# A change to a kernel

A Trainium2 kernel in raw Bass. Each change is traced through the code before it is run; then its result is given, and at the end why.

## The inputs

From the reference program:

~~~python
D_MODEL = 1024
BATCH = 1
SEQ = 1024
DEPTH = 2
CONV_WIDTH = D_MODEL // 2
CONV_HEADS = 8
CONV_K = 3
POOL_WIDTH = D_MODEL // 2
POOL_WINDOWS = (2, 4, 8, 16)
POOL_GROUPS = len(POOL_WINDOWS)
POOL_GROUP_DIM = POOL_WIDTH // POOL_GROUPS
MIX_WIDTH = CONV_WIDTH + POOL_WIDTH
IN_COLS = 4 * CONV_WIDTH + 2 * POOL_WIDTH
NORM_EPS = 1e-6
DEPTH_2 = 1
CHUNK = 64
Q_BLOCK = 128
GMLP_BLOCK = 128
A_GROUPS = 4
A_GDIM = 64
A_WIDTH = A_GROUPS * A_GDIM
B_HEADS = 4
B_QK_DIM = 64
B_V_DIM = 2 * B_QK_DIM
B_WIDTH = B_HEADS * B_V_DIM
C_HEADS = 4
C_HEAD_DIM = 64
C_WIDTH = C_HEADS * C_HEAD_DIM
IDX_HEADS = 8
IDX_DIM = 32
TOPK_MAX = 256
MIX_WIDTH_2 = A_WIDTH + B_WIDTH + C_WIDTH
FFN_HIDDEN = -(-8 * D_MODEL // (3 * 256)) * 256
OFF_A_U = 0
OFF_A_V = OFF_A_U + A_WIDTH
OFF_B_Q = OFF_A_V + A_WIDTH
OFF_B_K = OFF_B_Q + B_HEADS * 2 * B_QK_DIM
OFF_B_V = OFF_B_K + B_HEADS * 2 * B_QK_DIM
OFF_C_Q = OFF_B_V + B_WIDTH
OFF_C_K = OFF_C_Q + C_WIDTH
OFF_C_V = OFF_C_K + C_WIDTH
def setup_inputs(seed=0):
    out = dict(first_inputs(seed))
    for name, value in second_inputs(seed + 1).items():
        if name != "x":
            out[name + "_2"] = value
    return out
def setup_inputs(seed=0):
    import zlib
    import numpy as np
    out = dict(_drawn_inputs(seed))
    spreads = {}
    factors = {'gmlp_b_s_2': 3.404,
     'gmlp_ln_g_2': 7.49,
     'gmlp_ln_b_2': 37.571,
     'lam_q1_2': 4.993,
     'lam_k1_2': 3.666,
     'lam_k2_2': 3.278,
     'diff_subln_g_2': 5.303,
     'ln1_b_2': 2.675,
     'ln2_b_2': 2.84}
    for name, (base, spread) in spreads.items():
        noise = np.random.default_rng([zlib.crc32(name.encode()), seed]).standard_normal(out[name].shape)
        drawn = base * np.exp(spread * noise) if base else spread * noise
        out[name] = jnp.asarray(drawn.astype(out[name].dtype))
    for name, factor in factors.items():
        out[name] = (out[name] * factor).astype(out[name].dtype)
    return out
~~~

## The kernel

This version passes the check below. Parts that the changes do not touch are left out, as marked.

~~~python
import math
from contextlib import ExitStack, contextmanager
import concourse.bass as bass
from concourse import mybir
FP32 = mybir.dt.float32
FP32R = mybir.dt.float32r
INT32 = mybir.dt.int32
BF16 = mybir.dt.bfloat16
ALU = mybir.AluOpType
ACT = mybir.ActivationFunctionType
AX = mybir.AxisListType
P = 128
D = 1024
T = 1024
KT = D // P
TT = T // P
HALF = 512
# ... lines 18 to 24 left out
P1_ROLES = 6
SPLIT = 4
# ... lines 27 to 31 left out
AG, AD = 4, 64
# ... lines 33 to 53 left out
FG = 6
GROUPS = [FB % FG] + [FG] * (FB // FG)
F_AT = [sum(GROUPS[:g]) for g in range(len(GROUPS))]
# ... lines 57 to 71 left out
N_UNITS = 14
# ... lines 73 to 76 left out
UNIT_COLS = [P * n for n in range(2)] + [OFF_B_Q + P * n for n in range(8)] + [OFF_C_Q + P * n for n in range(4)]
# ... lines 78 to 96 left out
    def did(self, instruction):
        instruction.then_inc(self.sem, 1)
        self.n += 1
        self.eng.wait_ge(self.sem, self.n + self.off)
# ... lines 101 to 116 left out
def build(nc, x, c, w_ada, b_ada, g_pre, w_in, w_conv, w_pool, pool_scale, w_out, g_post,
# ... lines 118 to 127 left out
    with ExitStack() as ctx:
# ... lines 129 to 132 left out
        with ExitStack() as inner:
            act_hi = inner.enter_context(nc.sbuf_tensor("act_hi", [P, KT, T], FP32R))
            act_lo = inner.enter_context(nc.sbuf_tensor("act_lo", [P, KT, T], FP32R))
# ... lines 136 to 139 left out
        ones = sb("ones", [P, P])
# ... lines 141 to 156 left out
        with over() as t:
            w_raw = [t(f"w_raw{s}", [P, KT, P]) for s in range(2)]
            w_hi = [t(f"w_hi{s}", [P, KT, P], FP32R) for s in range(2)]
            w_lo = [t(f"w_lo{s}", [P, KT, P], FP32R) for s in range(2)]
# ... lines 161 to 186 left out
        with over() as t:
            t("under_vw_hi", [P, (TT + 2 + S_VW) * T + N_SEL * P])
            vw_hi = t("vw_hi", [P, KT, HALF], FP32R)
            vw_raw = t("vw_raw", [P, KT, HALF])
# ... lines 191 to 196 left out
        with over() as t:
            t("under_z", [P, KT, T])
            f_hi = t("f_hi", [P, FG, T], FP32R)
            f_lo = t("f_lo", [P, FG, T], FP32R)
            silu_buf = t("silu_buf", [P, T])
            f_buf = t("f_buf", [P, T])
            sq2 = t("sq2", [P, T])
            sum2 = t("sum2", [P, T])
            rstd2_diag = t("rstd2_diag", [P, T])
# ... lines 206 to 239 left out
        sqs2 = [sq2, silu_buf]
# ... lines 241 to 244 left out
        bank = [ctx.enter_context(nc.psum_tensor(f"pair{i}", [P, T], FP32)) for i in range(4)]
        scale_cols, shift_cols = bank[0][:, 256:256 + KT], bank[3][:, 0:KT]
        raw_loaded = [sem(f"raw_loaded{s}") for s in range(2)]
        hi_ready, lo_ready, unit_done = sem("hi_ready"), sem("lo_ready"), sem("unit_done")
# ... lines 249 to 287 left out
        UL = P1_UNITS + 2 * KT
# ... lines 289 to 291 left out
        U_FFN = U_OUT2 + 2 * KT
        U_GROUP = [U_FFN + sum(2 * n + KT for n in GROUPS[:g]) + (SPLIT if g else 0) for g in range(len(GROUPS))]
# ... lines 294 to 310 left out
        vw_loaded = [sem(f"vw_loaded{n}") for n in range(2)]
        (x_back, z_ready, z_added, mean_mm, xc_ready, sq2_ready, sq2_added, var_mm, ln2_var, ln2_rstd, ln_t,
         acc_init, g_act, f_mul, f_hi_done, f_lo_done, acc_added, lam_loaded) = (sem(n) for n in (
             "x_back", "z_ready", "z_added", "mean_mm", "xc_ready", "sq2_ready", "sq2_added", "var_mm", "ln2_var",
             "ln2_rstd", "ln_t", "acc_init", "g_act", "f_mul", "f_hi_done", "f_lo_done", "acc_added",
# ... lines 316 to 327 left out
        def half(a):
            return slice(a * HALF, (a + 1) * HALF)
        def x_square(k):
            return (u_buf, conv, gate_buf, cu[:, TAPS - 1:])[k // 2][:, half(k % 2)]
        def tiles(a):
# ... lines 333 to 343 stand in the diff
        @block.sync
        def _(sp):
            for t in range(TT):
# ... lines 347 to 349 left out
            def load(u, slot, src):
                sp.wait_ge(hi_ready, 1 + u)
                sp.wait_ge(lo_ready, 1 + u)
                sp.dma_start(w_raw[slot][:], src).then_inc(raw_loaded[slot], 16)
            def load_in(l, u, slot, j, r):
                load(u, slot, w_in_v[l, :, :, bass.ds(ROLE_AT[r] + j * P, P)])
            def load_out(l, n):
                load(l * UL + P1_UNITS + n, n % 2, w_out_v[l, :, :, n % KT * P:(n % KT + 1) * P])
            for l in range(LAYERS):
                for q in range(P1_LOOP):
# ... lines 360 to 365 left out
                    load_in(l, l * UL + q, q % 2, 0, HALF_ORDER[q // P1_ROLES][q % P1_ROLES])
# ... lines 367 to 369 left out
                for n in range(2 * KT):
                    load_out(l, n)
                    if l == LAYERS - 1 and n in (KT + 1, KT + 3):
# ... lines 373 to 375 left out
                        sp.dma_start(vw_raw[:, 4 * s_:4 * s_ + 4, :],
                                     w_in_2v[:, 4 * s_:4 * s_ + 4, OFF_B_V:OFF_B_V + HALF]).then_inc(vw_loaded[s_], 16)
            sp.wait_ge(hi_ready, 1 + U_IDX)
            sp.wait_ge(lo_ready, 1 + U_IDX)
# ... lines 380 to 386 left out
            def unit_load(n):
                u = U_PROJ + n
                sp.wait_ge(hi_ready, 1 + u)
                if n < 2:
                    sp.wait_ge(lo_ready, 1 + u)
                else:
                    sp.wait_ge(pool_lo, n - 1)
                src = w_in_2v[:, :, UNIT_COLS[n]:UNIT_COLS[n] + P] if n < N_UNITS else \
                    w_out_2v[:, :, (n - N_UNITS) % KT * P:((n - N_UNITS) % KT + 1) * P]
                sp.dma_start(w_raw[u % 2][:], src).then_inc(raw_loaded[u % 2], 16)
# ... lines 397 to 399 left out
            for s_ in range(2):
                for at, off, wd in ((0, A_W, A_W), (A_W, OFF_C_V, CH * CD)):
                    sp.dma_start(vw_raw[:, 4 * s_:4 * s_ + 4, at:at + wd], w_in_2v[:, 4 * s_:4 * s_ + 4, off:off + wd])\
                      .then_inc(vw_loaded[s_], 16)
# ... lines 404 to 427 left out
            for g, n in enumerate(GROUPS):
                ug = U_GROUP[g]
                first = 0
                if g == 0:
                    for q in range(2 * SPLIT):
                        load(ug + q, (ug + q) % 2, w_gu(q % SPLIT // 2, q % 2))
                    ug, first = ug + SPLIT, SPLIT // 2
# ... lines 435 to 460 left out
        def _(pool):
# ... lines 462 to 464 left out
            own.did(g.affine_select(out=identity[:], in_=identity[:], compare_op=ALU.not_equal, fill=1.0,
                                    base=0, pattern=[[-1, P]], channel_multiplier=1))
# ... lines 467 to 520 left out
            def unit_lo(n):
                u = U_PROJ + n
                pool.wait_ge(hi_ready, 1 + u + 2)
# ... lines 524 to 527 left out
            for s_ in range(2):
                pool.wait_ge(vw_hi_done, 3 + s_)
                g.tensor_tensor(vw_lo[:, 4 * s_:4 * s_ + 4, :], vw_raw[:, 4 * s_:4 * s_ + 4, :],
                                f32(vw_hi[:, 4 * s_:4 * s_ + 4, :]), ALU.subtract).then_inc(vw_lo_done, 1)
                unit_lo(2 + s_)
            pool.wait_ge(score_added, 4 * len(ROUNDS))
            g.iota(dist_bias[:], pattern=[[-1, T]], base=T - P, channel_multiplier=1,
# ... lines 535 to 540 left out
            def z_sum(a, ks):
                for k in ks:
                    pool.wait_ge(z_ready, a * KT + k + 1)
                    if k == 0:
                        i = g.tensor_copy(sum2[:, half(a)], z[:, k, half(a)])
                    else:
                        pool.wait_ge(z_added, a * (KT - 1) + k)
                        i = g.tensor_tensor(sum2[:, half(a)], sum2[:, half(a)], z[:, k, half(a)], ALU.add)
                    i.then_inc(z_added, 1)
            def sq_sum2(a, ks):
                for k in ks:
                    pool.wait_ge(sq2_ready, a * KT + k + 1)
                    pool.wait_ge(sq2_added, a * (KT - 1) + k - 1)
                    g.tensor_tensor(sum2[:, half(a)], sum2[:, half(a)], sqs2[k % 2][:, half(a)], ALU.add)\
                     .then_inc(sq2_added, 1)
            z_sum(0, range(KT - 1))
# ... lines 557 to 563 stand in the diff
                own.did(g.tensor_scalar(staged(t), staged(t), out_stat(t, NEG_MEAN), out_stat(t, RSTD), ALU.add, ALU.mult))
                own.did(g.tensor_tensor(staged(t), staged(t), g_row[:], ALU.mult))
                g.tensor_tensor(staged(t), staged(t), b_row[:], ALU.add).then_inc(out_pool, 1)
        @block.scalar
        def _(act):
# ... lines 569 to 576 left out
            for k in range(2):
                for i, a in enumerate(((ln1_g, ln1_b), (ln2_g, ln2_b))[k]):
# ... lines 579 to 581 left out
            for i, a in enumerate((lam_q1, lam_k1, lam_q2, lam_k2)):
                act.dma_start(lam_rows[:, i, :], a.broadcast_to([P, BQK])).then_inc(lam_loaded, 16)
            for s_ in (gate_done, p_copied, gp_done, g_act):
                act.sem_inc(s_, 1)
# ... lines 586 to 588 left out
            act.sem_inc(hi_ready, 2)
            for t in range(TT):
                act.wait_ge(x_tile[t], 16)
                A(x_junk[t], yT[:, t, :], ACT.Square, accum_out=rstd_col[:, t:t + 1]).then_inc(x_squared, 1)
# ... lines 593 to 598 left out
            def hi_at(u):
                act.wait_ge(unit_done, 1 + u)
                act.wait_ge(raw_loaded[u % 2], 16 * (u // 2 + 1))
                A(w_hi[u % 2][:], w_raw[u % 2][:], ACT.Copy).then_inc(hi_ready, 1)
            def hi_next(base, j, per, r):
                act.wait_ge(unit_done, 1 + base + per * j + r + 2)
                s_ = (base + r) % 2
                act.wait_ge(raw_loaded[s_], j * (8 * per) + 16 * ((base + r) // 2 + 2))
                A(w_hi[s_][:], w_raw[s_][:], ACT.Copy).then_inc(hi_ready, 1)
# ... lines 608 to 614 left out
            def y_hi(l, a, ks):
                for k in ks:
# ... lines 617 to 622 left out
                    A(act_hi[:, k, half(a)], yT[:, k, half(a)], ACT.Copy).then_inc(s_hi, 1)
# ... lines 624 to 641 left out
            def role(l, j, r, split=False):
                n = CB * l + j
                if r == 0:
                    act.wait_ge(c_used, 1 + n)
                    A(u_buf[:], bank[0][:], ACT.Copy).then_inc(u_copied, 1)
                if r == 3:
                    act.wait_ge(y_conv, 1 + n)
                    A(gate_buf[:], bank[3][:], ACT.Silu).then_inc(gate_done, 1)
                if r == 4:
                    act.wait_ge(mixed, 1 + n)
                    A(wpool_now, wpool_sb[:, bass.ds(CB * l + j, 1), :].rearrange("p a d -> p (a d)"),
                      ACT.Copy).then_inc(wpool_ready, 1)
                    act.wait_ge(pooled, 1 + n)
                    if split:
                        A(p_buf[:, PAD + HALF:], bank[0][:, half(1)], ACT.Copy).then_inc(p_copied, 1)
                    else:
                        A(p_buf[:, PAD:], bank[0][:], ACT.Copy).then_inc(p_copied, 1)
                if r == 5:
                    act.wait_ge(y_pool, 1 + n)
                    if split:
                        act.wait_ge(gp_half, 2 * l + 1)
                        A(gp_buf[:, half(0)], gp_buf[:, half(0)], ACT.Silu).then_inc(gp_half, 1)
                        A(gp_buf[:, half(1)], bank[1][:, half(1)], ACT.Silu).then_inc(gp_done, 1)
                    else:
                        A(gp_buf[:], bank[1][:], ACT.Silu).then_inc(gp_done, 1)
# ... lines 667 to 674 left out
            for r in range(2):
                act.wait_ge(raw_loaded[r], 16)
                A(w_hi[r][:], w_raw[r][:], ACT.Copy).then_inc(hi_ready, 1)
            act.wait_ge(mod_ready, 1)
            in_hi(0, 0, range(KT))
            for l in range(LAYERS):
                base, out0 = l * UL, l * UL + P1_UNITS
# ... lines 682 to 708 left out
                for q, r in enumerate(ROLE_ORDER):
# ... lines 710 to 712 left out
                    role(l, CB - 1, r)
# ... lines 714 to 717 left out
                own.did(A(table[:], ones[:, 0:1], ACT.Sqrt))
# ... lines 719 to 723 left out
                for d in range(KT):
# ... lines 725 to 732 left out
                    if l == 0 and d in (4, 5):
                        in_hi(1, 0, range(4 * (d - 4), 4 * (d - 3)))
                    if l and d in (1, 2):
# ... lines 736 to 744 stand in the diff
                    act.wait_ge(x_kept, 16)
                act.wait_ge(vc_done, t + 1)
                A(bv_nat[:, t, :], bank[0][:, half(t % 2)], ACT.Copy).then_inc(vc_copied, 1)
# ... lines 748 to 754 left out
            def v_hi(g, s_):
                act.wait_ge(vw_loaded[s_], 48)
                act.wait_ge(vc_done, TT)
                A(vw_hi[:, 4 * s_:4 * s_ + 4, :], vw_raw[:, 4 * s_:4 * s_ + 4, :], ACT.Copy).then_inc(vw_hi_done, 1)
            hi_next(U_IDX, 0, 2, 0)
            A(index_tmp, bank[2][0:64, :], ACT.Copy).then_inc(ik_copied, 1)
            for g in range(4):
                A(proj[32 * g:32 * g + 32, S_IK, :], bank[2][0:32, :], ACT.Copy).then_inc(ik_copied, 1)
            hi_next(U_IDX, 0, 2, 1)
            A(proj[:, S_IQ, :], bank[0][:], ACT.Copy).then_inc(iq_copied, 1)
            act.wait_ge(unit_done, 1 + U_IDX + 2 + 2)
            A(proj[:, S_IQ + 1, :], bank[1][:], ACT.Copy).then_inc(iq_copied, 1)
            act.wait_ge(raw_loaded[U_PROJ % 2 ^ 1], 16 * ((U_PROJ + 1) // 2 + 1))
            A(w_hi[(U_PROJ + 1) % 2][:], w_raw[(U_PROJ + 1) % 2][:], ACT.Copy).then_inc(hi_ready, 1)
# ... lines 769 to 784 left out
            def unit_hi(n):
                u = U_PROJ + n
                act.wait_ge(unit_done, 1 + u)
                act.wait_ge(raw_loaded[u % 2], 16 * (u // 2 + 1))
                A(w_hi[u % 2][:], w_raw[u % 2][:], ACT.Copy).then_inc(hi_ready, 1)
# ... lines 790 to 816 left out
            for n in range(2, N_UNITS):
# ... lines 818 to 830 left out
                if n < 6:
                    A(proj[:, UNIT_SLOT[n], :], o, ACT.Copy, scale=BQK ** -0.5 / slope(n - 2)).then_inc(p3_copied, 1)
                elif 10 <= n < 12:
                    A(proj[:, UNIT_SLOT[n], :], o, ACT.Copy, scale=q_scale[:, n - 10:n - 9]).then_inc(p3_copied, 1)
                else:
                    A(proj[:, UNIT_SLOT[n], :], o, ACT.Copy).then_inc(p3_copied, 1)
# ... lines 837 to 847 left out
            def turned(item, k):
# ... lines 849 to 853 left out
                A(probT[g % 2][:, 0:n], bank[2][:, 0:n], ACT.Copy).then_inc(pT_copied, 1)
# ... lines 855 to 859 left out
            for k in range(N_ITEMS):
# ... lines 861 to 864 left out
                if it == BH:
# ... lines 866 to 868 left out
                    A(junk[:], bank[3][:, 0:HALF], ACT.Square).then_inc(ob_sq, 1)
                    A(o_nat(i), bank[3][:, 0:HALF].rearrange("p (a c) -> p a c", a=2), ACT.Copy).then_inc(ob_taken, 1)
                if groups_of(k) == 2:
                    turned(k, 1)
                if i and it == 2:
                    act.wait_ge(cT_done, i)
                    A(act_hi[:, 6:8, (i - 1) * P:i * P], cT_bank, ACT.Copy).then_inc(c_hi, 1)
# ... lines 876 to 878 left out
            own.did(A(table[:], ones[:, 0:1], ACT.Sqrt))
# ... lines 880 to 882 left out
            A(act_hi[:, 6:8, T - P:T], cT_bank, ACT.Copy).then_inc(c_hi, 1)
            def o_turned(a):
                for h in range(BH):
                    act.wait_ge(obT_done, a * BH + h + 1)
                    A(act_hi[:, 2 + h, half(a)], bank[2 + h % 2][:, half(h // 2)], ACT.Identity, scale=sub_gain[:])\
                        .then_inc(s_hi, 1)
# ... lines 889 to 897 stand in the diff
            def x1_hi(a, ks):
                for k in ks:
                    act.wait_ge(ln_t, a * KT + k + 1)
# ... lines 901 to 907 left out
            for d in range(KT):
                hi_at(U_OUT2 + KT + d + 2)
                if d == 0:
                    ln_squares(0, range(4))
                if d == 1:
                    ln_squares(0, range(4, KT))
                if d == 3:
                    ln_sqrt(0)
                if d == 4:
                    x1_hi(0, range(4))
# ... lines 918 to 927 stand in the diff
            def gated(f, f_bank):
                act.wait_ge(f_mul, 1 + f)
                A(silu_buf[:], bank[f_bank][:], ACT.Silu).then_inc(g_act, 1)
            def f_rounded(f, at):
                act.wait_ge(f_mul, 1 + f + 1)
                A(f_hi[:, bass.ds(at, 1), :], f_buf[:].rearrange("p (a t) -> p a t", a=1), ACT.Copy)\
                    .then_inc(f_hi_done, 1)
            for f in range(SPLIT // 2):
                hi_at(U_FFN + SPLIT + 2 * f + 2)
                gated(f, 2 * f)
                hi_at(U_FFN + SPLIT + 2 * f + 3)
                f_rounded(f, f)
            for g, n in enumerate(GROUPS):
                last = g == len(GROUPS) - 1
                ug, first = U_GROUP[g], 0
                if g == 0:
                    ug, first = ug + SPLIT, SPLIT // 2
                act.wait_ge(unit_done, 1 + ug + 2 * first + 1)
                with loop(act, n - first) as j:
                    f = F_AT[g] + first + j
                    hi_next(ug + 2 * first, j, 2, 0)
                    gated(f, 0)
                    hi_next(ug + 2 * first, j, 2, 1)
# ... lines 951 to 958 left out
            def out_take(t):
                act.wait_ge(outT_done, t + 1)
                A(staged(t), bank[t % 2][:], ACT.Copy, accum_out=out_stat(t, SUM_1)).then_inc(out_copied, 1)
            def out_take_first(i):
                act.wait_ge(outT_done, TT // 2 + i + 1)
                t = TT // 2 + i
                A(staged(t)[:, half(0)], bank[i][:, half(0)], ACT.Copy, accum_out=out_stat(t, SUM_1)).then_inc(out_copied, 1)
# ... lines 966 to 1000 left out
        def _(dve):
# ... lines 1002 to 1074 left out
            def lo_at(u):
                dve.wait_ge(hi_ready, 1 + u + 2)
                v.tensor_tensor(w_lo[u % 2][:], w_raw[u % 2][:], f32(w_hi[u % 2][:]), ALU.subtract)\
                    .then_inc(lo_ready, 1)
            def lo_next(base, j, per, r):
                dve.wait_ge(hi_ready, 1 + base + per * j + r + 4)
                s_ = (base + r) % 2
                v.tensor_tensor(w_lo[s_][:], w_raw[s_][:], f32(w_hi[s_][:]), ALU.subtract)\
                    .then_inc(lo_ready, 1)
# ... lines 1084 to 1108 left out
                        v.tensor_tensor(xT[:, k, half(a)], xT[:, k, half(a)], yT[:, k, half(a)], ALU.add)\
                            .then_inc(x_even, 1)
            def x_lo(a, ks):
                for k in ks:
# ... lines 1113 to 1119 stand in the diff
                if r == 1:
                    dve.wait_ge(u_copied, n + 1)
                    v.tensor_tensor(cu[:, TAPS - 1:], bank[1][:], u_buf[:], ALU.mult).then_inc(c_used, 1)
                    dve.wait_ge(c_used, 1 + n + 1)
                    tap = ROW_CONV + l * TAPS * CB
                    own.did(v.tensor_scalar(conv[:], cu[:, 0:T], col(tap), None, ALU.mult))
                    for k in range(1, TAPS):
                        own.did(v.scalar_tensor_tensor(conv[:], cu[:, k:k + T], col(tap + k * CB), conv[:],
                                                       ALU.mult, ALU.add))
                if r == 2:
                    v.tensor_tensor(conv[:], bank[2][:], conv[:], ALU.mult).then_inc(b_used, 1)
                    dve.wait_ge(b_used, n + 1)
                if r == 3:
                    dve.wait_ge(gate_done, 1 + n + 1)
                    v.tensor_tensor(yT[:, bass.ds(j, 1), :].rearrange("p a t -> p (a t)"), conv[:], gate_buf[:],
                                    ALU.mult).then_inc(y_conv, 1)
                if r == 4:
                    dve.wait_ge(p_copied, 1 + n + 1)
                    own.did(v.tensor_tensor(win_a[:, PAD:], p_buf[:, PAD:], p_buf[:, PAD - 1:PAD - 1 + T], ALU.add))
                    src, dst = win_a, win_b
                    for k in range(len(WINDOWS) - 1):
                        s = 2 << k
                        own.did(v.scalar_tensor_tensor(dst[:, PAD:], src[:, PAD - s:PAD - s + T],
# ... lines 1143 to 1148 stand in the diff
                                           ALU.mult, ALU.subtract).then_inc(pooled, 1)
                    dve.wait_ge(pooled, 1 + n + 1)
                if r == 5:
                    dve.wait_ge(gp_done, 1 + n + 1)
                    dve.wait_ge(mixed, 1 + n + 1)
                    v.scalar_tensor_tensor(yT[:, bass.ds(CB + j, 1), :].rearrange("p a t -> p (a t)"), bank[2][:],
                                           col(ROW_PSCALE + l * CB), gp_buf[:], ALU.mult, ALU.mult)\
                        .then_inc(y_pool, 1)
                    if l == 0:
                        dve.wait_ge(late_col, j + 2)
                        v.tensor_tensor(mod_all[:, bass.ds((ADA_EARLY + j) * KT, KT)], bank[3][:, 0:KT],
                                        params[:, bass.ds(ROW_B_ADA + (ADA_EARLY + j) * KT, KT)], ALU.add)\
                            .then_inc(late_taken, 1)
            in_scale(0, 0, range(KT))
            shift_add(range(2, SHIFT_ON_PE))
            for r in range(2):
                lo_at(r)
# ... lines 1166 to 1170 left out
            for l in range(LAYERS):
                base, out0 = l * UL, l * UL + P1_UNITS
# ... lines 1173 to 1181 left out
                else:
                    lo_at(base + 2)
                    rooted(3, 1)
                    y_normed(0, 1, range(2))
                    lo_at(base + 3)
                    y_normed(0, 1, range(2, 6))
                    lo_at(base + 4)
                    y_normed(0, 1, range(6, KT))
                    lo_at(base + 5)
                    rooted(4, 1)
                    in_scale(1, 1, range(2))
                    for k in range(2, KT):
                        in_lo(1, 1, range(k - 2, k - 1))
                        in_scale(1, 1, range(k, k + 1))
                        if k == 2:
                            lo_at(base + 6)
                        if k == 5:
                            lo_at(base + 7)
# ... lines 1200 to 1207 stand in the diff
                    for q, r in enumerate(ROLE_ORDER):
                        lo_next(base + P1_LOOP, j, P1_ROLES, q)
                        role(l, j + 1, r)
                        if l == 0 and q < KT // 2:
                            late_pieces(j + 1, range(2 * q, 2 * q + 2))
                for q, r in enumerate(ROLE_ORDER):
                    if q == P1_ROLES - 1:
                        y_lo(l, 0, range(KT - 1))
                    lo_next(base + P1_LOOP, CB - 2, P1_ROLES, q)
                    role(l, CB - 1, r)
# ... lines 1218 to 1225 left out
                for d in range(KT):
                    lo_at(out0 + d + 2)
                    if d < 2:
                        y_lo(l, 1, range(4 * d, 4 * d + 4))
                for d in range(KT):
                    lo_at(out0 + KT + d + 2)
# ... lines 1232 to 1245 left out
                            in_lo(1, 0, range(4))
                        if d == 6:
                            in_lo(1, 0, range(4, KT))
# ... lines 1249 to 1256 stand in the diff
            rooted(6, 1)
            for k in range(KT):
                y_normed(1, 1, range(k, k + 1))
# ... lines 1260 to 1275 left out
            for n, (i, a, w, hh) in enumerate(ROUNDS):
                sc = score[:, sel_at(i) + a:sel_at(i) + a + w]
                for g in range(4):
# ... lines 1279 to 1281 left out
                    if h == 0:
                        x_ = v.tensor_scalar(sc, r, index_w[:, i, h:h + 1], None, ALU.mult)
                    else:
                        x_ = v.scalar_tensor_tensor(sc, r, index_w[:, i, h:h + 1], sc, ALU.mult, ALU.add)
                    x_.then_inc(score_added, 1)
# ... lines 1287 to 1498 left out
            def z_add(a, d):
                dve.wait_ge(unit_done, 2 + U_OUT2 + a * KT + d + 1)
# ... lines 1501 to 1528 left out
            def x1_start(a, ks):
                for k in ks:
                    dve.wait_ge(s_lo, SP_X1 + a * KT + k + 1)
                    v.tensor_scalar(z[:, k, half(a)], z[:, k, half(a)], params2[:, KT + k:KT + k + 1], ALPHA,
                                    ALU.add, ALU.mult).then_inc(acc_init, 1)
            o_turned_low(0)
            dve.wait_ge(x_back, 16)
            for d in range(KT):
                lo_at(U_OUT2 + d + 2)
# ... lines 1538 to 1540 left out
            for d in range(KT):
                lo_at(U_OUT2 + KT + d + 2)
# ... lines 1543 to 1553 left out
                    x1_lo(0, range(2))
                if d == 6:
                    x1_lo(0, range(2, 5))
                if d == 7:
# ... lines 1558 to 1568 stand in the diff
                if k == 4:
                    lo_at(U_FFN + 5)
            x1_lo(1, range(KT - 2, KT))
            dve.sem_inc(acc_added, 2)
            def f_product(f, f_bank):
                dve.wait_ge(g_act, 1 + f + 1)
                v.tensor_tensor(f_buf[:], silu_buf[:], bank[f_bank + 1][:], ALU.mult).then_inc(f_mul, 1)
            def f_low(f, at):
                dve.wait_ge(f_hi_done, f + 1)
                v.tensor_tensor(f_lo[:, bass.ds(at, 1), :].rearrange("p a t -> p (a t)"), f_buf[:],
                                f32(f_hi[:, bass.ds(at, 1), :].rearrange("p a t -> p (a t)")), ALU.subtract)\
                    .then_inc(f_lo_done, 1)
                dve.wait_ge(f_lo_done, f + 1)
            for f in range(SPLIT // 2):
                lo_at(U_FFN + SPLIT + 2 * f + 2)
                if f == 0:
                    x1_start(1, range(KT))
                    dve.wait_ge(acc_init, 2 * KT)
                lo_at(U_FFN + SPLIT + 2 * f + 3)
                dve.wait_ge(unit_done, 2 + U_FFN + SPLIT + 2 * f + 2)
                f_product(f, 2 * f)
                f_low(f, f)
            def accumulate(d, b, a=None):
                zz = z[:, bass.ds(d, 1), :].rearrange("p a t -> p (a t)") if a is None else z[:, d, half(a)]
                o = bank[b][:] if a is None else bank[b][:, half(a)]
                v.tensor_tensor(zz, o, zz, ALU.add).then_inc(acc_added, 1)
            for g, n in enumerate(GROUPS):
                last = g == len(GROUPS) - 1
                ug, first = U_GROUP[g], 0
                if g == 0:
                    ug, first = ug + SPLIT, SPLIT // 2
                dve.wait_ge(unit_done, 1 + ug + 2 * first + 1)
# ... lines 1601 to 1606 left out
                if not last:
# ... lines 1608 to 1611 left out
                    dve.wait_ge(acc_added, 2 + (g + 1) * KT)
            def last_add(a, d):
                dve.wait_ge(unit_done, 2 + U_LAST + a * KT + d + 1)
# ... lines 1615 to 1664 left out
        def _(pe):
            mm = nc.tensor.matmul
# ... lines 1667 to 1684 left out
            def token_cols(src, o, a, first, last):
                for t in range(TT // 2):
                    i_ = mm(o[:, a * HALF + t:a * HALF + t + 1], src[:, a * HALF + t * P:a * HALF + (t + 1) * P],
                            ones[:, 0:1], start=first and t == 0, stop=last and t == TT // 2 - 1)
                return i_
            def spread(a, n):
                pe.wait_ge(diag_ready, n)
                mm(bank[2][:, half(a)], ones[:], rstd_diag[:, half(a)], start=True, stop=True).then_inc(rstd_spread, 1)
# ... lines 1693 to 1711 left out
            def product(u, slot, pair, split=None, kt=KT, hi=act_hi, lo=act_lo, sems=(s_hi, s_lo)):
                pe.wait_ge(hi_ready, 1 + u + 2)
                pe.wait_ge(lo_ready, 1 + u + 2)
                for k in range(kt):
                    if split is not None:
                        pe.wait_ge(sems[0], split + k + 1)
                        pe.wait_ge(sems[1], split + k + 1)
                    for w, a in ((w_hi, hi), (w_hi, lo), (w_lo, hi)):
                        for h in range(2):
                            i = mm(bank[pair][:, h * HALF:(h + 1) * HALF], w[slot][:, k, :],
                                   a[:, k, h * HALF:(h + 1) * HALF],
                                   start=(k == 0 and w is w_hi and a is hi), stop=(k == kt - 1 and w is w_lo))
                i.then_inc(unit_done, 1)
            def half_product(u, b, a, wait_split=None, order=range(KT), hi=act_hi, lo=act_lo, between=None, tokens=None):
# ... lines 1726 to 1729 left out
                for k in order:
# ... lines 1731 to 1734 left out
                    for w, x_ in ((w_hi, hi), (w_hi, lo), (w_lo, hi)):
                        i_ = mm(o, w[u % 2][:, k, :], x_[:, k, tokens], start=(k == order[0] and w is w_hi and x_ is hi),
                                stop=(k == order[-1] and w is w_lo))
                i_.then_inc(unit_done, 1)
            def half_pair(u, banks, a, wait_split, kt=KT, hi=act_hi, lo=act_lo, tokens=None, second=None):
                pe.wait_ge(hi_ready, 1 + u + 2)
                pe.wait_ge(lo_ready, 1 + u + 2)
                tokens = half(a if tokens is None else tokens)
                def row(n, k):
                    for w, x_ in ((w_hi, hi), (w_hi, lo), (w_lo, hi)):
                        i_ = mm(bank[banks[n]][:, half(a)], w[(u + n) % 2][:, k, :], x_[:, k, tokens],
                                start=(k == 0 and w is w_hi and x_ is hi), stop=(k == kt - 1 and w is w_lo))
                    if k == kt - 1:
                        i_.then_inc(unit_done, 1)
                for k in range(kt):
                    wait_split(k)
                    row(0, k)
                    if k == 2:
                        pe.wait_ge(hi_ready, 1 + u + 3)
                        pe.wait_ge(lo_ready, 1 + u + 3)
# ... lines 1755 to 1763 left out
            def by_halves(u, slot, pair):
                pe.wait_ge(hi_ready, 1 + u + 2)
                pe.wait_ge(lo_ready, 1 + u + 2)
                for h in range(2):
                    for k in range(KT):
                        for w, a in ((w_hi, act_hi), (w_hi, act_lo), (w_lo, act_hi)):
                            i = mm(bank[pair][:, half(h)], w[slot][:, k, :], a[:, k, half(h)],
                                   start=(k == 0 and w is w_hi and a is act_hi), stop=(k == KT - 1 and w is w_lo))
                    i.then_inc(unit_done if h else turn_half, 1)
            def mixing(l, j):
# ... lines 1774 to 1777 left out
                for h in range(2):
                    i = mm(bank[2][:, h * HALF:(h + 1) * HALF], wpool_now,
# ... lines 1780 to 1783 left out
                    pe.wait_ge(gate_done, 1 + n + 1)
                    columns(late_sum, bank[3]).then_inc(late_col, 1)
            def input_turn(l, j):
# ... lines 1787 to 1794 stand in the diff
                pe.wait_ge(u_copied, n + 1)
                product(u + 3, 1, 0)
                pe.wait_ge(gate_done, 1 + n)
                if l == 0:
                    pe.wait_ge(late_taken, 1 + j)
                product(u + 4, 0, 3)
# ... lines 1801 to 1808 left out
            def x_stat(a, k0):
                for k in (k0, k0 + 1):
                    pe.wait_ge(xsq_ready, a * KT + k + 1)
                    for t in range(TT // 2):
                        i = mm(bank[3][:, a * HALF + t:a * HALF + t + 1], x_square(k)[:, t * P:(t + 1) * P], ones[:, 0:1],
                               start=k == 0 and t == 0, stop=k == KT - 1 and t == TT // 2 - 1)
                if k == KT - 1:
                    i.then_inc(stat_done, 1)
            for l in range(LAYERS):
                base, out0 = l * UL, l * UL + P1_UNITS
                for q, r in enumerate(HALF_ORDER[0]):
                    chain_step = None
                    if l and q < 2:
# ... lines 1822 to 1841 stand in the diff
                            pe.wait_ge(p_half, l + 1)
                            half_pair(base + P1_ROLES, (r % SPLIT, HALF_ORDER[1][1] % SPLIT), 1,
                                      lambda k: split_at((4 * l + 1) * KT, k),
# ... lines 1845 to 1854 left out
                    half_product(base + P1_ROLES + q, r % SPLIT, 1,
# ... lines 1856 to 1870 left out
                for d in range(KT):
# ... lines 1872 to 1878 left out
                    half_product(out0 + KT + d, d % 2, 1, (lambda k: split_at((4 * l + 3) * KT, k)) if d == 0 else None,
                                 between=chain_spread)
# ... lines 1881 to 1886 left out
            def v_chunk(n, between=(), middle=None):
# ... lines 1888 to 1893 left out
                for k in range(KT):
# ... lines 1895 to 1901 left out
                    for c_, (x_, w) in enumerate(((act_hi, vw_hi), (act_lo, vw_hi), (act_hi, vw_lo))):
                        i_ = mm(o, x_[:, k, t * P:(t + 1) * P], w[:, k, :], start=(k == 0 and c_ == 0),
# ... lines 1904 to 1909 left out
            def index_round(n):
                i, a, w, hh = ROUNDS[n]
                if n == 0:
                    pe.wait_ge(iq_copied, 2)
                    pe.wait_ge(ik_copied, 5)
                    for t in range(TT):
                        i_ = tr(bank[3][:, t * 64:(t + 1) * 64], index_tmp[:, t * P:(t + 1) * P], identity[0:64, 0:64])
# ... lines 1917 to 1924 left out
            def unit(n, pair, between=()):
# ... lines 1926 to 1928 left out
                for k in range(KT):
                    for w, a in ((w_hi, act_hi), (w_hi, act_lo), (w_lo, act_hi)):
                        for h in range(2):
                            i_ = mm(bank[pair][:, h * HALF:(h + 1) * HALF], w[u % 2][:, k, :],
# ... lines 1933 to 1959 left out
            for g in range(AG):
                i_ = tr(bank[2][:, g * P:(g + 1) * P], ws_raw[:, g, :], identity[:])
            i_.then_inc(wsT_done, 1)
            for n in range(2, N_UNITS):
# ... lines 1964 to 1970 left out
                if n == MIX_AFTER:
                    pe.wait_ge(v_normed, 1)
                    for c_ in range(MIX_CHUNKS):
                        b, a = divmod(c_, 2)
                        for gg in range(2):
                            for t in range(HALF // P):
                                tt = a * (HALF // P) + t
                                i_ = mm(bank[2 + a][AD * gg:AD * (gg + 1), b * HALF + t * P:b * HALF + (t + 1) * P],
# ... lines 1979 to 1982 left out
            def logits(q):
# ... lines 1984 to 1995 left out
                for m in range(2):
                    at = slice(64 * m, 64 * m + 64)
                    i_ = mm(bank[m][:, off:off + w], proj[at, q_, i * P:(i + 1) * P], proj[at, k_, a:a + w],
                            start=not picked, stop=True)
                i_.then_inc(logits_done, 1)
            def turn(item, k):
# ... lines 2002 to 2008 left out
                for t in range(i + 1):
                    i_ = tr(bank[2][:, t * P:(t + 1) * P], prob[item % 3][k][:, t * P:(t + 1) * P], identity[:])
                i_.then_inc(pT_done, 1)
            def values(item, k):
# ... lines 2013 to 2019 left out
                for t in range(i + 1):
# ... lines 2021 to 2025 left out
                    i_ = mm(o, probT[g % 2][:, t * P:(t + 1) * P], w, start=(t == 0), stop=(t == i))
                i_.then_inc(pv_done, 1)
            def c_turn(i):
# ... lines 2029 to 2031 left out
                for b in range(2):
                    i_ = tr(cT_bank[:, b, :], c_nat[:, b * P:(b + 1) * P], identity[:])
                i_.then_inc(cT_done, 1)
# ... lines 2035 to 2054 left out
            def o_turn(a):
                pe.wait_ge(ob_normed, a + 1)
                for h in range(BH):
# ... lines 2058 to 2061 left out
                    for n in range(TT // 2):
                        i_ = tr(bank[2 + h % 2][:, half(h // 2)][:, n * P:(n + 1) * P],
                                o_nat(4 * a + n)[:, h // 2, (h % 2) * P:(h % 2 + 1) * P], identity[:])
                    i_.then_inc(obT_done, 1)
# ... lines 2066 to 2072 left out
            def ln_mean(a):
                pe.wait_ge(z_added, (a + 1) * (KT - 1))
                mm(bank[2][:, half(a)], ones[:], sum2[:, half(a)], start=True, stop=False)
# ... lines 2076 to 2085 stand in the diff
                mm(bank[2][:, half(a)], ones[:], rstd2_diag[:, half(a)], start=True, stop=True).then_inc(rstd2_spread, 1)
            o_turn(0)
            for d in range(KT):
                if d >= 2:
# ... lines 2090 to 2105 left out
            for q in range(SPLIT):
# ... lines 2107 to 2110 left out
                half_product(U_FFN + q, q, 0, (lambda k: x1_split(0, k)) if q == 0 else None,
                             between=(lambda: ln_spread(1)) if q == 3 else None)
                if q == 0:
                    ln_mean(1)
                if q == 2:
                    ln_variance(1)
# ... lines 2117 to 2122 stand in the diff
                    ug, first = ug + SPLIT, SPLIT // 2
                with loop(pe, n - first) as j:
                    f = F_AT[g] + first + j
                    for r, pair_used in ((0, g_act), (1, f_mul)):
                        pe.wait_ge(pair_used, 1 + f)
# ... lines 2128 to 2138 stand in the diff
            def turn_rows(o, t, ks):
                for k in ks:
                    i_ = tr(o[:, k * P:(k + 1) * P], z[:, k, t * P:(t + 1) * P], identity[:])
                return i_
            A_DONE = 2 + len(GROUPS) * KT
            def out_turn(t):
                pe.wait_ge(acc_added, A_DONE)
# ... lines 2146 to 2148 left out
            for a in range(2):
                for d in range(KT):
                    pe.wait_ge(acc_added, 2 + (len(GROUPS) - 1 + a) * KT + d - 1)
                    if a + d == 0:
                        half_pair(U_LAST, (2, 3), 0, f_split, GROUPS[-1], f_hi, f_lo,
                                  second=lambda: pe.wait_ge(acc_added, 2 + (len(GROUPS) - 1) * KT))
                    if a or d >= 2:
                        half_product(U_LAST + a * KT + d, 2 + d % 2, a, None, range(GROUPS[-1]), f_hi, f_lo)
# ... lines 2157 to 2159 left out
                    if a and d == 5:
                        pe.wait_ge(acc_added, A_DONE + KT // 2)
# ... lines 2162 to 2165 left out
            pe.wait_ge(acc_added, A_DONE + KT - 1)
            for i in range(3):
                turn_rows(bank[i], TT // 2 + i, range(KT // 2, KT - 1))
            pe.wait_ge(acc_added, A_DONE + KT)
# ... lines 2170 to 2188 left out
~~~

## The check

Each version is built for the chip and then run in the instruction-level simulator with its race detector on. The run must end, and the outputs must be finite and agree with the reference within bounds. A version can fail by a data race, a semaphore race, a deadlock, NaN or inf, wrong values, a read of memory that it has not written, or a refusal by the build. The simulator fills memory that was never written with NaN and refuses most reads of bytes that still belong to an earlier tile.

## Change 1, to the kernel above

~~~diff
--- before.py
+++ after.py
@@ -333,11 +333,14 @@
             return slice(a * TT // 2, (a + 1) * TT // 2)
         def staged(t):
             return act_region[:, t, :]
+        def late_square(k):
+            return (f_buf[:, half(0)], f_buf[:, half(1)], rstd2_diag[:, half(0)])[k - ON_DVE]
         def out_stat(t, c_):
             return o_ss[:, t, c_:c_ + 1]
         SUM_1, SUM_2, NEG_MEAN, RSTD = range(4)
         g_row, b_row = sq2, sum2
         ON_POOL = (0, 1, 2, 4)
+        ON_DVE = 5
         ADA_EARLY = 2
         SHIFT_ON_PE = 6
         block = ctx.enter_context(nc.Block())
@@ -557,7 +560,7 @@
             z_sum(1, range(1))
             sq_sum2(0, range(1, KT))
             z_sum(1, range(1, KT - 1))
-            sq_sum2(1, range(1, KT))
+            sq_sum2(1, range(1, ON_DVE))
             pool.wait_ge(rows_loaded, 32)
             for n, t in enumerate(ON_POOL):
                 pool.wait_ge(out_rstd, t + 1)
@@ -736,9 +739,9 @@
                         x_hi(0, range(4 * (d - 1), 4 * d))
                     if l and d == 2:
                         act.dma_start(x_mid[:, :, half(0)], xT[:, :, half(0)]).then_inc(x_kept, 16)
-                    if l and d in (5, 6):
-                        act.wait_ge(vw_loaded[d - 5], 16)
-                        A(vw_hi[:, 4 * (d - 5):4 * (d - 4), :], vw_raw[:, 4 * (d - 5):4 * (d - 4), :], ACT.Copy)\
+                    if l and d in (4, 5):
+                        act.wait_ge(vw_loaded[d - 4], 16)
+                        A(vw_hi[:, 4 * (d - 4):4 * (d - 3), :], vw_raw[:, 4 * (d - 4):4 * (d - 3), :], ACT.Copy)\
                             .then_inc(vw_hi_done, 1)
             def b_leave(t):
                 if t == 0:
@@ -889,9 +892,13 @@
             def ln_squares(a, ks):
                 for k in ks:
                     act.wait_ge(xc_ready, a * KT + k + 1)
-                    if k >= 3:
-                        act.wait_ge(sq2_added, a * (KT - 1) + k - 2)
-                    A((sqs2[k % 2] if k else sum2)[:, half(a)], z[:, k, half(a)], ACT.Square).then_inc(sq2_ready, 1)
+                    if a and k >= ON_DVE:
+                        o = late_square(k)
+                    else:
+                        if k >= 3:
+                            act.wait_ge(sq2_added, a * (KT - 1) + k - 2)
+                        o = (sqs2[k % 2] if k else sum2)[:, half(a)]
+                    A(o, z[:, k, half(a)], ACT.Square).then_inc(sq2_ready, 1)
             def ln_sqrt(a):
                 act.wait_ge(ln2_var, a + 1)
                 A(rstd_col[:, tiles(a)], rstd_col[:, tiles(a)], ACT.Sqrt).then_inc(ln2_rstd, 1)
@@ -918,10 +925,11 @@
                 if d == 5:
                     x1_hi(0, range(4, KT))
             hi_at(U_FFN + 2)
-            ln_squares(1, range(KT))
+            ln_squares(1, range(5))
             hi_at(U_FFN + 3)
+            ln_squares(1, range(5, KT))
+            ln_sqrt(1)
             hi_at(U_FFN + 4)
-            ln_sqrt(1)
             x1_hi(1, range(4))
             hi_at(U_FFN + 5)
             x1_hi(1, range(4, KT))
@@ -1113,7 +1121,7 @@
                     dve.wait_ge(s_hi, SP_X + a * KT + k + 1)
                     v.tensor_tensor(act_lo[:, k, half(a)], xT[:, k, half(a)], f32(act_hi[:, k, half(a)]), ALU.subtract)\
                         .then_inc(s_lo, 1)
-            def role(l, j, r):
+            def role(l, j, r, between=None):
                 n = CB * l + j
                 def col(row):
                     return params[:, bass.ds(row + j, 1)]
@@ -1143,6 +1151,8 @@
                                                        win_on[:, k, bass.ds(j, 1)], src[:, PAD:],
                                                        ALU.mult, ALU.add))
                         src, dst = dst, src
+                        if between and k == 1:
+                            between()
                     own.did(v.tensor_tensor(src[:, PAD:PAD + 16], src[:, PAD:PAD + 16],
                                             win_fix[:, bass.ds(j, 1), :].rearrange("p a t -> p (a t)"), ALU.mult))
                     v.scalar_tensor_tensor(win_a[:, PAD:], src[:, PAD:], win_inv[:, bass.ds(j, 1)], p_buf[:, PAD:],
@@ -1200,8 +1210,9 @@
                     in_lo(1, 1, range(KT - 2, KT))
                 dve.wait_ge(s_lo, (4 * l + 2) * KT)
                 for q, r in enumerate((4, None, 1, 2, 3, 5)):
-                    lo_at(base + P1_ROLES + q + 2)
-                    role(l, 0, r)
+                    if l == 0 or q != 1:
+                        lo_at(base + P1_ROLES + q + 2)
+                    role(l, 0, r, (lambda: lo_at(base + P1_ROLES + 3)) if l and q == 0 else None)
                     if l == 0 and r is None:
                         late_pieces(0, range(6, KT))
                 with loop(dve, CB - 2, own, 8) as j:
@@ -1249,8 +1260,8 @@
                     else:
                         if d in (2, 3):
                             x_lo(0, range(4 * (d - 2), 4 * (d - 1)))
-                        if d in (6, 7):
-                            s_ = d - 6
+                        if d in (5, 6):
+                            s_ = d - 5
                             dve.wait_ge(vw_hi_done, 1 + s_)
                             v.tensor_tensor(vw_lo[:, 4 * s_:4 * s_ + 4, :], vw_raw[:, 4 * s_:4 * s_ + 4, :],
                                             f32(vw_hi[:, 4 * s_:4 * s_ + 4, :]), ALU.subtract).then_inc(vw_lo_done, 1)
@@ -1558,11 +1569,15 @@
                     x1_lo(0, range(5, KT))
             lo_at(U_FFN + 2)
             ln_center(1, range(KT))
+            x1_start(0, range(3))
             lo_at(U_FFN + 3)
-            x1_start(0, range(KT))
-            lo_at(U_FFN + 4)
+            for k in range(ON_DVE + 1, KT):
+                dve.wait_ge(sq2_ready, KT + k + 1)
+                own.did(v.tensor_tensor(late_square(ON_DVE), late_square(ON_DVE), late_square(k), ALU.add))
+            x1_start(0, range(3, KT))
             ln_root(1)
             ln_scale(1, range(2))
+            lo_at(U_FFN + 4)
             for k in range(2, KT):
                 x1_lo(1, range(k - 2, k - 1))
                 ln_scale(1, range(k, k + 1))
@@ -1787,8 +1802,8 @@
                 n = CB * l + j
                 u = l * UL + P1_LOOP + P1_ROLES * (j - 1)
                 pe.wait_ge(p_copied, 1 + n)
+                product(u, 0, 0)
                 pe.wait_ge(gp_done, 1 + n)
-                product(u, 0, 0)
                 product(u + 1, 1, 1)
                 pe.wait_ge(y_pool, 1 + n)
                 product(u + 2, 0, 2)
@@ -1822,20 +1837,20 @@
                         pe.wait_ge(o_copied, 2 * KT - 1 + q)
                     if l and q == 1:
                         chain_step = lambda: spread(1, 5)
+                    if l and q == 2:
+                        chain_step = lambda: x_stat(1, 0)
                     if l and q == 3:
-                        chain_step = lambda: x_stat(1, 2)
-                    if l and q == 4:
-                        chain_step = lambda: x_stat(1, 6)
-                    if l and q == 5:
-                        chain_step = lambda: spread(1, 6)
+                        chain_step = lambda: x_stat(1, 4)
                     half_product(base + q, r % SPLIT, r // SPLIT, (lambda k: split_at(4 * l * KT, k)) if q == 0 else None,
                                  between=chain_step, tokens=0)
                     if l and q == 0:
                         y_stat(0, 1, 3)
                     if l and q == 2:
-                        x_stat(1, 0)
+                        x_stat(1, 2)
                     if l and q == 3:
-                        x_stat(1, 4)
+                        x_stat(1, 6)
+                    if l and q == 4:
+                        spread(1, 6)
                 for q, r in enumerate(HALF_ORDER[1]):
                     if l and q < 2:
                         if q == 0:
@@ -2076,10 +2091,14 @@
                 pe.wait_ge(z_ready, (a + 1) * KT)
                 mm(bank[2][:, half(a)], ones[:], z[:, KT - 1, half(a)], start=False, stop=True).then_inc(mean_mm, 1)
             def ln_variance(a):
-                pe.wait_ge(sq2_added, (a + 1) * (KT - 1))
-                for t in range(TT // 2):
-                    i_ = mm(bank[3][:, a * HALF + t:a * HALF + t + 1], sum2[:, a * HALF + t * P:a * HALF + (t + 1) * P],
-                            ones[:, 0:1], start=t == 0, stop=t == TT // 2 - 1)
+                pe.wait_ge(sq2_added, KT - 1 if a == 0 else KT - 1 + ON_DVE - 1)
+                if a:
+                    pe.wait_ge(acc_init, 4)
+                sums = [sum2[:, half(0)]] if a == 0 else [sum2[:, half(1)], late_square(ON_DVE)]
+                for n, src in enumerate(sums):
+                    for t in range(TT // 2):
+                        i_ = mm(bank[3][:, a * HALF + t:a * HALF + t + 1], src[:, t * P:(t + 1) * P], ones[:, 0:1],
+                                start=n + t == 0, stop=n == len(sums) - 1 and t == TT // 2 - 1)
                 i_.then_inc(var_mm, 1)
             def ln_spread(a):
                 pe.wait_ge(diag2_ready, a + 1)
@@ -2117,6 +2136,13 @@
             half_pair(U_FFN + SPLIT, (0, 1), 1, lambda k: x1_split(1, k))
             for q in range(2, SPLIT):
                 half_product(U_FFN + SPLIT + q, q, 1)
+            def down_rows(r, slot, k, n):
+                for w, x_ in ((w_hi, f_hi), (w_hi, f_lo), (w_lo, f_hi)):
+                    for h in range(2):
+                        i_ = mm(bank[2 + r][:, half(h)], w[slot][:, k, :], x_[:, k, half(h)],
+                                start=(k == 0 and w is w_hi and x_ is f_hi), stop=(k == n - 1 and w is w_lo))
+                if k == n - 1:
+                    i_.then_inc(unit_done, 1)
             for g, n in enumerate(GROUPS):
                 ug, first = U_GROUP[g], 0
                 if g == 0:
@@ -2128,11 +2154,23 @@
                         product(ug + 2 * (j + first) + r, (ug + r) % 2, r)
                 if g < len(GROUPS) - 1:
                     with loop(pe, KT // 2) as j:
-                        for r in range(2):
-                            pe.wait_ge(acc_added, 1 + g * KT + 2 * j + r)
-                            product(ug + 2 * n + 2 * j + r, (ug + r) % 2, 2 + r,
-                                    split=F_AT[g] if r == 0 else None, kt=n, hi=f_hi, lo=f_lo,
-                                    sems=(f_hi_done, f_lo_done))
+                        pe.wait_ge(acc_added, 1 + g * KT + 2 * j)
+                        pe.wait_ge(hi_ready, 1 + ug + 2 * n + 2 * j + 2)
+                        pe.wait_ge(lo_ready, 1 + ug + 2 * n + 2 * j + 2)
+                        for k in range(n - 1):
+                            pe.wait_ge(f_hi_done, F_AT[g] + k + 1)
+                            pe.wait_ge(f_lo_done, F_AT[g] + k + 1)
+                            down_rows(0, ug % 2, k, n)
+                        pe.wait_ge(acc_added, 1 + g * KT + 2 * j + 1)
+                        pe.wait_ge(hi_ready, 1 + ug + 2 * n + 2 * j + 3)
+                        pe.wait_ge(lo_ready, 1 + ug + 2 * n + 2 * j + 3)
+                        for k in range(2):
+                            down_rows(1, (ug + 1) % 2, k, n)
+                        pe.wait_ge(f_hi_done, F_AT[g] + n)
+                        pe.wait_ge(f_lo_done, F_AT[g] + n)
+                        down_rows(0, ug % 2, n - 1, n)
+                        for k in range(2, n):
+                            down_rows(1, (ug + 1) % 2, k, n)
             def f_split(k):
                 pe.wait_ge(f_hi_done, F_AT[-1] + k + 1)
                 pe.wait_ge(f_lo_done, F_AT[-1] + k + 1)
~~~

### Trace

1. The hunks in order.
- New names `late_square(k)` (halves of `f_buf`, `rstd2_diag` half 0) and `ON_DVE = 5`.
- Pool: `sq_sum2(1, …)` stops at k=4.
- ACT: `vw_hi` copies move to d 4, 5. The squares for a=1, k≥5 go to `late_square`. `ln_squares(1)` is split around `hi_at(U_FFN + 3)`, and `ln_sqrt(1)` moves before `hi_at(U_FFN + 4)`.
- DVE: `role` gets `between`. In layer 1 the lo of `base+P1_ROLES+3` moves into role 4. `vw_lo` moves to d 5, 6. Late squares are added between two parts of `x1_start(0)`. `lo_at(U_FFN + 4)` moves later.
- PE: the `gp_done` wait moves below `product(u, 0, 0)`. `x_stat`/`spread` move earlier in layer 1. `ln_variance(1)` sums two sources. The down product is interleaved by `down_rows` over pairs 2 and 3.

2. Semaphore offsets. `product(u)` waits `hi_ready >= u+3`. DVE waits `unit_done >= 2+U+1` for unit U. `hi_at(u)` waits `unit_done >= 1+u`, which is unit u-2 done. `load(u)` waits hi and lo of u-2. FFN_HIDDEN = 2816, so FB = 22 and GROUPS = [4, 6, 6, 6].

3. Squares, a=1. k=0 goes to `sum2`, 1 and 3 to `silu_buf`, 2 and 4 to `sq2`. k=3 waits `sq2_added >= 8`, which is Pool's add of k=1. k=4 waits 9. Pool makes 4 increments, ending at 7+4 = 11. PE waits `KT - 1 + ON_DVE - 1` = 11, exact. k=5, 6, 7 go to three places that Pool does not read, so they need no wait of that kind.

4. Is `rstd2_diag` half 0 free for k=7? Its reader is PE's `ln_spread(0)`, and that result feeds the scaling of half 0. DVE's `x1_lo(0, …)` calls precede `ln_center(1, …)`, whose `xc_ready` the ACT square waits for. Half 0's spread is therefore complete. `ln_spread(1)` reads half 1, a separate range.

5. Is `f_buf` free? Its first use of its own is `f_product`. It sits between `silu_buf` and `sq2` in the same overlay, which already carry squares earlier. At this time all second-block output units are done. The overlays beneath are left out. The later overwrite by `f_product` waits unit `U_FFN+SPLIT+1`, which PE finishes after `ln_variance(1)`; PE matmuls complete in program order.

6. Late adds. For k=6 DVE waits `sq2_ready >= 15`, for k=7 it waits 16. ACT increments in order, and 14 was k=5. Both adds go through `own.did`, so the read after write on one engine has a wait. All operands are fp32 SBUF tensors on all 128 partitions from partition 0.

7. Does PE see the sum? It waits `acc_init >= 4`. `x1_start(0, range(3))` gives 3; the fourth comes from `x1_start(0, range(3, KT))`, issued after both `own.did` waits. The printed code has no earlier `acc_init` increment, and the later `wait_ge(acc_init, 2 * KT)` = 16 agrees with 8+8. So the fourth increment does prove the sum.

8. PSUM in `ln_variance(1)`. Columns 512..515 of pair 3 lie in one 2 KiB bank. `start` holds only at n+t = 0, clearing the bits. t=1..3 of source 0 overwrite, and source 1 adds on all four. `stop` is on the last. The unit in flight at q=3 uses `bank[3]` half 0, another physical bank.

9. Cycle check around U_FFN (U).
- ACT: hi(U+2), squares 0–4, hi(U+3) after unit U+1, squares 5–7, sqrt, hi(U+4) after unit U+2.
- DVE: lo(U+2), centre (needs the mean issued after unit U), three starts, lo(U+3), late adds, root, scale, lo(U+4).
- PE: unit U+2, variance (11 and 4 are reachable), then unit U+3 with hi and lo ready, whose `between` waits for the root. The root needs variance and sqrt, neither of which waits on U+3. Unit U+4 needs lo(U+4), which needs only unit U+2. No cycle. At k=4, lo(U+5) needs hi(U+5), after `x1_hi(1, range(4))`, which has `ln_t` for k 0–3 already.

10. Does another line wait for `sq2_added` 14, such as the DMA into `g_row`/`b_row`? Printed lines show none; lines 435 to 460 are left out.

11. `vw` moves. At ACT's d=5, `hi_at(out0+KT+7)` already needs a load that SP issues after the vw DMA at n=KT+3, so any SP wait before that DMA has cleared; d=4 is alike. DVE at d=5 waits `vw_hi_done` 1, produced at ACT's d=4; at d=6 it waits 2, produced at d=5 before hi(KT+8). Bytes under `vw_hi` before that: overlay lines left out.

12. `between` in role 4. The windows loop runs k=0, 1, 2, so it fires once. lo order stays +2, +3, +4, and layer 0 still calls every `lo_at`. hi(+3) needs unit +1. In layer 1 that is the second unit of `half_pair`, with lo(+1) already given by `lo_at(base + 7)`. ACT's printed role 4 waits `pooled >= 1+n`, the previous item, not the one DVE is still computing. `p_copied` is already passed. No printed cycle.

13. `gp_done`. `product(u, 0, 0)` writes pair 0, guarded by `p_copied`. `gp_done` guards pair 1, and `product(u+1, 1, 1)` still follows it.

14. Layer 1 statistics. In unit 2 PE waits squares 0, 1. DVE makes `y_normed(0, 1, range(2))` before lo(base+3), needing only the spread in unit 1. In unit 3 squares 4, 5 follow `range(2, 6)`, before lo(base+4). After unit 3, squares 6, 7 follow lo(base+4), which needs unit 2. `spread(1, 6)` after unit 4 follows lo(base+5), needing unit 3. If ACT made squares 0, 1 only after hi(base+4), there would be a cycle; its lines 682 to 708 are left out. Bank 3 half 1 and bank 2 half 1 are touched by none of roles 0..5 (slots r%4, r//4). The earlier reader, `rooted(3, 1)`, ended before `diag_ready` 5.

15. `down_rows`, g=0, n=4, j=0. Row 0 takes k 0–2, row 1 takes k 0, 1, row 0 takes k=3 (increment), row 1 takes k 2, 3 (increment). Each k is used once per row, with starts at k=0 in separate pairs. For n=6: 0–4, 0–1, 5, 2–5. `f_hi_done`/`f_lo_done` cover every k before use. Slots ug%2 and (ug+1)%2 match the old ones.

16. New order: unit 2j now also waits for `acc_added >= 2+gKT+2j`, which is accumulation 2j-1, and for hi/lo of 2j+1. At j=0 that is 2+gKT, already met. At j=3, accumulation 5 needs unit 5, complete earlier on PE. hi(2j+1) needs unit 2j-1. At j=0, ACT's `hi_next(…, j, 2, 1)` of the last gate trip supplies hi(ug+2n+1) after the last up unit. A cycle would need DVE to put lo(2j+2) before accumulation 2j-1; lines 1608 to 1611 are left out, and nothing printed says so.

17. Weighing. No printed line yields a fault. The riskiest new access is PE's read of the late sum in `f_buf`, closed by `pe.wait_ge(acc_init, 4)`. The residual risk is a hang through unseen ACT or DVE order in steps 14 and 16, or an unseen wait on `sq2_added`. The forecast is a pass.

Verdict before the run: it passes the check (chance of passing: 78 in 100).

### Result

The version passed the check. It also gave the right result on a Trainium2 chip.

## Why change 1 passed

A near version failed with a semaphore race:

~~~text
SemaphoreRace: DVE (I-6194) increments semaphore 233:sq2_added from 11 to 14 and is not ordered after Pool (I-1180)'s wait for it >= 10, which can be met by Pool (I-1177) (incremented it to 10) and also by this update: on hardware the wait may pass after either.
~~~

From that version to this one:

~~~diff
--- before.py
+++ after.py
@@ -1575,5 +1575,4 @@
                 dve.wait_ge(sq2_ready, KT + k + 1)
                 own.did(v.tensor_tensor(late_square(ON_DVE), late_square(ON_DVE), late_square(k), ALU.add))
-            dve.sem_inc(sq2_added, KT - 1 - (ON_DVE - 1))
             x1_start(0, range(3, KT))
             ln_root(1)
@@ -2093,5 +2092,7 @@
                 mm(bank[2][:, half(a)], ones[:], z[:, KT - 1, half(a)], start=False, stop=True).then_inc(mean_mm, 1)
             def ln_variance(a):
-                pe.wait_ge(sq2_added, (a + 1) * (KT - 1))
+                pe.wait_ge(sq2_added, KT - 1 if a == 0 else KT - 1 + ON_DVE - 1)
+                if a:
+                    pe.wait_ge(acc_init, 4)
                 sums = [sum2[:, half(0)]] if a == 0 else [sum2[:, half(1)], late_square(ON_DVE)]
                 for n, src in enumerate(sums):
~~~

The weak point is how PE learns that both halves of the split sum are finished. Pool adds squares 1 to 4 and takes `sq2_added` from 7 to 11. DVE adds squares 6 and 7 into `late_square(ON_DVE)`.

The near version signalled the DVE part with `dve.sem_inc(sq2_added, KT - 1 - (ON_DVE - 1))`, which is +3, so that PE could keep waiting for 14. DVE's only condition there is `sq2_ready` up to 16. ACT's k=4 square waits only for `sq2_added` 9 and its later squares wait for no count of it. The +3 is therefore ordered neither after Pool's k=4 wait for 10 nor after Pool's own k=3 increment, which should meet it. That is the message's pair: Pool's wait for `>= 10` and DVE's step `from 11 to 14`. The rule: a wait must not be reachable by a different increment that is ordered neither after the wait nor after the increments that the wait counted.

The passing version leaves `sq2_added` to Pool in this phase. PE waits for `KT - 1 + ON_DVE - 1` = 11 and, for a=1, `pe.wait_ge(acc_init, 4)`. Three starts precede the late adds. The fourth follows both `own.did` waits on DVE, the only engine that increments `acc_init` in the printed code, so 4 proves the late sum.

The trace in hindsight. Steps 3, 6 and 7 decided it: 11 from Pool alone, and the fourth `acc_init` after both `own.did` waits.

Step 9 says of lo(U+4) that it "needs only unit U+2". In the printed order it also follows `ln_root(1)` and `ln_scale(1, range(2))` on DVE, and its hi copy follows `ln_sqrt(1)` on ACT. The variance and the spread for these stand before unit U+4 on PE, so there is still no cycle.

Steps 10, 11, 14 and 16 rested on left-out lines. The pass settles their doubts for the checked run: no hang from ACT's or DVE's unseen order, no stranded wait for `sq2_added` 14, no clash under `vw_hi`.

To carry over. When part of a semaphore-counted accumulation moves to another engine, check whether the new engine's increment is ordered after each wait between the old engine's own steps that it could meet, or after the increments that such a wait counted. If it is ordered after neither, order it so, or give the consumer a separate count whose value is reached only after the moved work.
